# A change to a kernel

A Trainium2 kernel in Tile for eight cores. Each change is traced through the code before it is run; then its result is given, and at the end why.

## The inputs

From the reference program:

~~~python
D_MODEL = 1024
BATCH = 1
SEQ = 512
DEPTH = 2
RET_HEADS = 8
RET_DK = 64
RET_DV = 128
RET_CHUNK = 128
RET_THETA = 10000.0
DSA_HEADS = 8
DSA_DIM = 64
ROT_DIM = DSA_DIM // 4
ROPE_THETA = 500000.0
IDX_HEADS = 4
IDX_DIM = 64
TOPK_MAX = 256
Q_BLOCK = 128
RWKV_HEADS = 8
RWKV_DIM = 64
DECAY_LORA = 64
AAA_LORA = 64
GATE_LORA = 128
RWKV_GN_EPS = 64e-5
D_FF = 2816
RMS_EPS = 1e-6
NEG_INF = -1e30
N_BRANCH = 3
RET_WIDTH = RET_HEADS * RET_DV
DSA_WIDTH = DSA_HEADS * DSA_DIM
RWKV_WIDTH = RWKV_HEADS * RWKV_DIM
RET_SIZES = (RET_HEADS * RET_DK, RET_HEADS * RET_DK, RET_HEADS * RET_DV, RET_HEADS * RET_DV)
DSA_SIZES = (DSA_HEADS * DSA_DIM, DSA_DIM, DSA_DIM, IDX_HEADS * IDX_DIM, IDX_DIM, IDX_HEADS)
RWKV_SIZES = (RWKV_WIDTH, RWKV_WIDTH, RWKV_WIDTH, DECAY_LORA, AAA_LORA, GATE_LORA)
GATE_COLS = N_BRANCH * D_MODEL
GROUP_SIZES = (sum(RET_SIZES), sum(DSA_SIZES), sum(RWKV_SIZES), GATE_COLS)
N_IN = sum(GROUP_SIZES)
~~~

The reference program's inputs, by name, type and shape, before any split over the cores:

~~~text
x: bfloat16 [1, 512, 1024]
norm_ffa: bfloat16 [2, 1024]
ffa_w_in: bfloat16 [2, 1024, 5632]
ffa_w_out: bfloat16 [2, 2816, 1024]
norm_mix: bfloat16 [2, 1024]
w_in: bfloat16 [2, 1024, 8900]
rwkv_mu: bfloat16 [2, 1792]
rwkv_w0: bfloat16 [2, 512]
rwkv_w2: bfloat16 [2, 64, 512]
rwkv_a0: bfloat16 [2, 512]
rwkv_a2: bfloat16 [2, 64, 512]
rwkv_g2: bfloat16 [2, 128, 512]
rwkv_k_k: bfloat16 [2, 512]
rwkv_k_a: bfloat16 [2, 512]
rwkv_r_k: bfloat16 [2, 8, 64]
rwkv_ln_w: bfloat16 [2, 512]
rwkv_ln_b: bfloat16 [2, 512]
p_ret: bfloat16 [2, 1024, 1024]
p_dsa: bfloat16 [2, 512, 1024]
p_rwkv: bfloat16 [2, 512, 1024]
w_out: bfloat16 [2, 1024, 1024]
norm_ffb: bfloat16 [2, 1024]
ffb_w_in: bfloat16 [2, 1024, 5632]
ffb_w_out: bfloat16 [2, 2816, 1024]
norm_final: bfloat16 [1024]
~~~

## The kernel

This version passes the check below. Parts that the changes do not touch are left out, as marked.

~~~python
import numpy as np
import ml_dtypes
import concourse.bass as bass
from concourse import mybir
from concourse.kernels.custom_comms.mesh import tile_mesh_einops_device
BF = mybir.dt.bfloat16
F32 = mybir.dt.float32
AF = mybir.ActivationFunctionType
OP = mybir.AluOpType
AX = mybir.AxisListType
W8 = ("core_a", "core_b", "hbm")
G8 = [list(range(8))]
T, D, L = 512, 1024, 2
FS = 352
HT = 256
# ... lines 16 to 33 left out
def _tables():
# ... lines 35 to 46 left out
    S = np.concatenate([-rs.T, rs.T], 0)
    t["ropeC"] = np.concatenate([C, C * 0.125], 0).astype(bf)
    t["ropeS"] = np.concatenate([S, S * 0.125], 0).astype(bf)
# ... lines 50 to 56 left out
    S = np.zeros((64, T))
    C[0:8] = dc.T
    C[8:16] = dc.T
    S[0:8] = -ds_.T
    S[8:16] = ds_.T
    t["dsaC"] = np.concatenate([C, C], 0).astype(bf)
    t["dsaS"] = np.concatenate([S, S], 0).astype(bf)
# ... lines 64 to 82 left out
    lv = []
    for l in range(7):
        b = 1 << l
        lv.append(((i[:, None] // (2 * b) == i[None, :] // (2 * b)) & ((i[:, None] // b) % 2 == 1) & ((i[None, :] // b) % 2 == 0)).astype(np.float32))
    t["mL0"] = lv[0].astype(bf)
    t["mLT"] = np.concatenate([m.T for m in lv], 1).astype(bf)
# ... lines 89 to 91 left out
    names = ("mE", "mL0", "mLT", "permD", "permR", "dsaC", "dsaS", "ropeC", "ropeS", "i64z", "cent")
    cols, off = [], {}
    for n in names:
# ... lines 95 to 98 left out
        cols.append(v)
# ... lines 100 to 104 left out
def kernel(tc, ins, outs):
    nc = tc.nc
    V, A, PE, P, SP = nc.vector, nc.scalar, nc.tensor, nc.gpsimd, nc.sync
# ... lines 108 to 113 left out
    const = tc.sbuf_pool(name="const", bufs=1)
    wts = tc.sbuf_pool(name="wts", bufs=2)
    act = tc.sbuf_pool(name="act", bufs=1)
    one = tc.sbuf_pool(name="one", bufs=1)
    psA = tc.psum_pool(name="psA", bufs=3)
    psB = tc.psum_pool(name="psB", bufs=5)
    def gather(o, i, pat, stream):
        tile_mesh_einops_device(tc, o, i, repeat=pat, replica_groups=G8, stream=stream)
    def alltoall(o, i, pat, stream):
        tile_mesh_einops_device(tc, o, i, rearrange=pat, replica_groups=G8, stream=stream)
    with const as cp, wts as wp, act as ap, one as op_, psA as pa, psB as pb:
        def mmt(shape=(128, 2, HT), dt=F32):
            return pa.tile(list(shape), dt, name="mm", tag="mm")
        def hdt(shape, dt=F32):
            return pb.tile(list(shape), dt, name="hd", tag="hd")
# ... lines 129 to 135 stand in the diff
        SP.dma_start(out=ident[:], in_=tabs["identb"][:, :])
        identf = cp.tile([128, 128], F32, name="identf")
        A.dma_start(out=identf[:], in_=tabs["identf"][:, :])
        pvs = cp.tile([128, 2, 14], BF, name="pvs")
        P.memset(pvs[:], 0.0)
        for j, n in enumerate(("norm_ffa", "norm_mix", "norm_ffb")):
            A.dma_start(out=pvs[:, :, j : j + 1], in_=ins[n][:, :].rearrange("l p -> p l").unsqueeze(2))
        gfin = cp.tile([128, 1], BF, name="gfin")
        lora = cp.tile([128, 2, 64], BF, name="lora")
        g2w = cp.tile([128, 2, 64], BF, name="g2w")
        W = {}
        chain = []
        depth = [3]
        def ld(o, i):
# ... lines 150 to 153 left out
            chain.append(d)
        mu = ins["rwkv_mu"]
        def vec(eng, r0, r1, j, src):
            eng.dma_start(out=pvs[r0:r1, :, j : j + 1], in_=src.rearrange("l p -> p l").unsqueeze(2))
        def load_vecs():
# ... lines 159 to 165 left out
            A.dma_start(out=gfin[:], in_=ins["norm_final"][:].unsqueeze(1))
# ... lines 167 to 169 left out
        def load_fi(l, s):
            wi = wp.tile([128, 8, 2 * FS], BF, name="ffwi", tag="ffwi")
            src = ins["ff" + s + "_w_in"][l].rearrange("(k p) f -> p k f", p=128)
            for k in (0, 4):
                ld(wi[:, k : k + 4, 0:FS], src[:, k : k + 4, bass.ds(pid * FS, FS)])
                ld(wi[:, k : k + 4, FS : 2 * FS], src[:, k : k + 4, bass.ds(pid * FS + 8 * FS, FS)])
            W["ffi", l, s] = wi
        def load_fo(l, s):
            wo = wp.tile([128, 3, D], BF, name="ffwo", tag="ffwo", bufs=1)
            so = ins["ff" + s + "_w_out"][l]
            ld(wo[:, 0, :], so[0:128, :])
            ld(wo[:, 1, :], so[128:256, :])
            ld(wo[0:96, 2, :], so[256:352, :])
            W["ffo", l, s] = wo
        def load_mix(l):
            wm = wp.tile([128, 8, NCOL], BF, name="wm", tag="wm", bufs=1)
            src = ins["w_in"][l].rearrange("(k p) f -> p k f", p=128)
            def seg(dst, base, n, dyn=0):
                st = 8 if n <= 64 else (2 if n > 256 else 4)
                for k in range(0, 8, st):
                    if dyn:
                        ld(wm[:, k : k + st, dst : dst + n], src[:, k : k + st, bass.ds(pid * dyn + base, n)])
                    else:
                        ld(wm[:, k : k + st, dst : dst + n], src[:, k : k + st, base : base + n])
            R = 4036
# ... lines 195 to 199 left out
            seg(C_WA, R + 1536, 256)
            seg(C_DK, 3584, 64)
            seg(C_KI, 3968, 64)
            seg(C_R, R, 64, 64)
            seg(C_K, R + 512, 64, 64)
# ... lines 205 to 207 left out
            seg(C_V, R + 1024, 64, 64)
# ... lines 209 to 224 left out
            W["wm", l] = wm
            pr = wp.tile([128, 8, 128], BF, name="pr", tag="pr", bufs=1)
            pd = wp.tile([128, 4, 128], BF, name="pd", tag="pd", bufs=1)
            pw = wp.tile([64, 8, 128], BF, name="pw", tag="pw", bufs=1)
            wo = wp.tile([128, 8, 128], BF, name="wo", tag="wo", bufs=1)
# ... lines 230 to 232 left out
            ld(wo[:], ins["w_out"][l].rearrange("(k p) f -> p k f", p=128))
            W["pr", l], W["pd", l], W["pw", l], W["wo", l] = pr, pd, pw, wo
        load_fi(0, "a")
        load_fo(0, "a")
        ncol = sum(w for _, w in toff.values())
        big = cp.tile([128, ncol], BF, name="c_big")
        dynb = cp.tile([128, 512], BF, name="c_dynb")
        dynf = cp.tile([128, 528], F32, name="c_dynf")
# ... lines 241 to 249 left out
        ct = {k: big[:, o : o + w] for k, (o, w) in toff.items()}
        ct["cent"] = big[0:64, toff["cent"][0] : toff["cent"][0] + 64]
        ct["cbias"], ct["cscore"] = dynb[:, 0:256], dynb[:, 256:512]
        ct["decay"], ct["ownCS"] = dynf[:, 0:512], dynf[:, 512:528]
        onesb = cp.tile([128, 1], BF, name="onesb")
        V.memset(onesb[:], 1.0)
        mhalf = cp.tile([128, 4], F32, name="mhalf")
        V.memset(mhalf[:], -0.5)
        scanm = cp.tile([64, HT], F32, name="scanm")
# ... lines 259 to 261 left out
        xr = [cp.tile([128, HT], F32, name=f"xr{h}") for h in range(2)]
        for h in range(2):
            ps = hdt([128, 2, 128], BF)
            for j in range(2):
                PE.transpose(ps[:, j, :], xin[:, 2 * h + j, :], ident[:])
            V.tensor_copy(xr[h][:].rearrange("p (a b) -> p a b", a=2), ps[:])
        msgs = [cp.tile([128, HT + 6], BF, name=f"msg{h}") for h in range(2)]
        kT = cp.tile([65, T], BF, name="kT")
        vd = cp.tile([128, 4, 65], BF, name="vd")
        eL = cp.tile([64, 4, 129], F32, name="eL")
        sw = cp.tile([128, 2], F32, name="sw")
        for h in range(2):
            P.memset(msgs[h][:, 0:2], 0.0)
        P.memset(kT[64:65, :], 1.0)
        P.memset(vd[:, :, 64:65], 1.0)
        P.memset(eL[:, :, 0:1], 1.0)
        P.memset(sw[:, 1:2], 0.0)
        def rsq(o, i, n, scale, eps, floor=None):
            if floor is None:
                P.tensor_scalar(out=o, in0=i, scalar1=scale, scalar2=eps, op0=OP.mult, op1=OP.add)
            else:
                P.tensor_scalar(out=o, in0=i, scalar1=floor, scalar2=None, op0=OP.max)
            P.tensor_tensor(out=o, in0=o, in1=mhalf[:, 0:n], op=OP.pow)
        def send_a(h, g):
# ... lines 286 to 288 left out
            A.activation(m[:, 2 : HT + 2], xr[h][:], AF.Copy, scale=g)
            return m, sq
        def send_b(h, msq):
# ... lines 292 to 297 left out
            xg = ap.tile([128, 8, HT + 6], BF, name="xg", tag=f"xg{h}")
# ... lines 299 to 317 left out
        class Ffn:
# ... lines 319 to 327 left out
            def ev(self, j):
# ... lines 329 to 332 left out
                th = ap.tile([128, HT], F32, name="fth", tag="fth", bufs=2)
                A.activation(th[0:m, :], g[0:m, :], AF.Tanh, scale=0.5)
                u = ap.tile([128, HT], F32, name="fu", tag="fu", bufs=2)
                V.tensor_tensor(out=u[0:m, :], in0=ps[0:m, 1, :], in1=rb[0:m, :], op=OP.mult)
                V.tensor_tensor(out=u[0:m, :], in0=u[0:m, :], in1=g[0:m, :], op=OP.mult)
                a = ap.tile([128, HT], BF, name="fa", tag=f"fa{j}", bufs=2)
                V.scalar_tensor_tensor(out=a[0:m, :], in0=th[0:m, :], scalar=1.0, in1=u[0:m, :], op0=OP.add, op1=OP.mult)
                self.acts.append((a, m))
            def out(self, b):
                if b == 0:
                    self.snd = ap.tile([128, 8, HT], BF, name="snd", tag="snd", bufs=2)
                ps = hdt([128, 2, HT])
                for q in range(2):
                    d = 2 * b + q
                    for k in range(3):
                        a, m = self.acts[k]
                        PE.matmul(ps[:, q, :], self.wo[0:m, k, 128 * d : 128 * d + 128], a[0:m, :], start=(k == 0), stop=(k == 2))
                if b % 2:
                    A.activation(self.snd[:, 2 * b : 2 * b + 2, :], ps[:], AF.Copy)
                else:
                    V.tensor_copy(self.snd[:, 2 * b : 2 * b + 2, :], ps[:])
            def a2a(self):
                self.rcv = ap.tile([128, 8, HT], BF, name="rcv", tag="rcv", bufs=2)
                alltoall(self.rcv[:], self.snd[:], "R p S f -> S p R f", f"h{self.h}")
            def sum(self):
                h = self.h
                ps = hdt([128, HT])
                for r in range(8):
                    PE.matmul(ps[:], ident[:], self.rcv[:, r, :], start=(r == 0), stop=(r == 7))
                V.scalar_tensor_tensor(out=xr[h][:], in0=ps[:], scalar=0.25, in1=xr[h][:], op0=OP.mult, op1=OP.add)
        ET = mybir.EngineType
        def ffns(stages):
            if True:
                pend = None
                for l, s, gn in stages:
                    f0 = Ffn(l, s, 0)
                    rt0 = stat_a(f0.xg, 0)
# ... lines 370 to 385 left out
                    rt1 = stat_a(f1.xg, 1)
# ... lines 387 to 411 left out
                def t0():
                    p_[0].sum()
                    if p_[1] is not None:
                        hold.append(send_a(1, p_[1]))
# ... lines 416 to 418 left out
        def mixer(l, tail, g2):
            xgs = [xs[0], None]
            wm = W["wm", l]
# ... lines 422 to 424 left out
            V.tensor_scalar(out=om[:], in0=pf[:], scalar1=-1.0, scalar2=1.0, op0=OP.mult, op1=OP.add)
# ... lines 426 to 428 left out
            V.tensor_scalar(out=ka1[:], in0=pf[:, 10:11], scalar1=-0.5, scalar2=1.0, op0=OP.mult, op1=OP.add)
            rkm = op_.tile([64, 64], BF, name="rkm", tag="rkm")
            V.tensor_copy(rkm[:], pf[0:64, 11:12].to_broadcast([64, 64]))
            xo = op_.tile([128, 8, 128], BF, name="xo", tag="xo")
            def norm(h, rb, ks=(0, 4)):
                xg = xgs[h]
                for k in ks:
                    x_ = xg[:, k : k + 4, 2 : HT + 2]
                    V.tensor_tensor(out=x_, in0=x_, in1=rb[:].unsqueeze(1).to_broadcast([128, 4, HT]), op=OP.mult)
            def own(h):
                xg = xgs[h]
                if h:
                    P.tensor_copy(xg[:, :, 1:2], xgs[0][:, :, HT + 1 : HT + 2])
                for d in range(2):
                    V.tensor_copy(xo[:, :, 64 * d + 32 * h : 64 * d + 32 * h + 32], xg[:, :, bass.ds(pidv * 32 + 2, 32)])
            def projF(c0, h, prev=0):
                ps = mmt((128, HT + prev))
                for k in range(8):
                    PE.matmul(ps[:], wm[:, k, c0 : c0 + 128], xgs[h][:, k, 2 - prev : HT + 2], start=(k == 0), stop=(k == 7))
# ... lines 448 to 453 left out
            def rope(c0, h, perm, C, S, o0, o1):
                ps = projF(c0, h)
                k0 = ap.tile([128, HT], BF, name="dk0", tag="dk0", bufs=2)
                A.activation(k0[:], ps[:], AF.Copy)
# ... lines 458 to 460 left out
                t1 = ap.tile([128, HT], BF, name="dk1", tag="dk1")
                V.tensor_tensor(out=t1[:], in0=k0[:], in1=C[:, sl(h)], op=OP.mult)
                t2 = ap.tile([128, HT], BF, name="dk2", tag="dk2")
                V.tensor_tensor(out=t2[:], in0=p2[:], in1=S[:, sl(h)], op=OP.mult)
                V.tensor_tensor(out=o0, in0=t1[0:64, :], in1=t2[0:64, :], op=OP.add)
                V.tensor_tensor(out=o1, in0=t1[64:128, :], in1=t2[64:128, :], op=OP.add)
            def dsa_k(h):
                return rope(C_DK, h, ct["permD"], ct["dsaC"], ct["dsaS"], kT[0:64, sl(h)], kiT[:, sl(h)])
            def shift_a(ps, mucol, n):
                tmp = ap.tile([128, HT], F32, name="tsm", tag="tsm", bufs=2)
                A.activation(tmp[0:n, :], ps[0:n, 1 : HT + 1], AF.Copy, scale=om[0:n, mucol : mucol + 1])
                return tmp
            def shift_b(dst, ps, tmp, mucol, a, b):
                V.scalar_tensor_tensor(out=dst, in0=ps[a:b, 0:HT], scalar=pf[a:b, mucol : mucol + 1], in1=tmp[a:b, :], op0=OP.mult, op1=OP.add)
            rS = op_.tile([64, T], F32, name="rS", tag="rS")
# ... lines 476 to 479 left out
            AR = op_.tile([64, 4, 2, 128], BF, name="AR", tag="AR")
# ... lines 481 to 484 left out
            E2 = op_.tile([128, 4, 2, 128], BF, name="E2", tag="E2")
            BKT = op_.tile([128, 4, 2, 64], BF, name="BKT", tag="BKT")
            WUr = op_.tile([128, 4, 128], BF, name="WUr", tag="WUr")
            WU = op_.tile([128, 4, 128], BF, name="WU", tag="WU")
# ... lines 489 to 495 stand in the diff
                wa = ap.tile([128, HT], BF, name="wa", tag="wa")
                tmp = shift_a(ps, 4, 128)
                shift_b(wa[:], ps, tmp, 4, 0, 128)
                A.activation(wa[0:64, :], wa[0:64, :], AF.Tanh)
# ... lines 500 to 503 left out
                shift_b(rS[:, s], ps, tmp, 3, 0, 64)
# ... lines 505 to 517 left out
                tw = ap.tile([64, HT], F32, name="tw", tag="tw")
                A.activation(tw[:], pl[:], AF.Tanh, bias=hf[0:64, 7:8], scale=0.5)
                ta = ap.tile([64, HT], F32, name="ta", tag="ta")
                A.activation(ta[:], pl2[:], AF.Tanh, bias=hf[0:64, 8:9], scale=0.5)
                lw = ap.tile([64, HT], F32, name="lw", tag="lw")
                c0 = -0.5 * float(np.exp(-0.5))
                V.tensor_scalar(out=lw[:], in0=tw[:], scalar1=c0, scalar2=c0, op0=OP.mult, op1=OP.add)
                Lc = ap.tile([64, HT], F32, name="Lc", tag="Lc")
                V.tensor_tensor_scan(out=Lc[:], data0=scanm[:], data1=lw[:], initial=0.0, op0=OP.mult, op1=OP.add)
                enL = ap.tile([64, HT], F32, name="enL", tag="enL")
                A.activation(enL[:], Lc[:], AF.Exp, scale=-1.0)
                A.activation(eL[:, 2 * h : 2 * h + 2, 1:129], Lc[:].rearrange("p (c t) -> p c t", c=2), AF.Exp)
                yield
                pk = hdt([64, HT])
                for j in range(2):
# ... lines 533 to 539 stand in the diff
                P.tensor_tensor(out=Kh[:, s], in0=kh[:], in1=enL[:], op=OP.mult)
                V.scalar_tensor_tensor(out=ta[:], in0=ta[:], scalar=1.0, in1=kk[:], op0=OP.add, op1=OP.mult)
# ... lines 542 to 548 stand in the diff
                ps = projF(C_V, h, 1)
                tmp = shift_a(ps, 6, 64)
                shift_b(vv[0:64, s], ps, tmp, 6, 0, 64)
                A.activation(vv[64:128, s], ps[64:128, 1 : HT + 1], AF.Copy)
                yield
                pt2 = hdt([128, 2, 128], BF)
                for j in range(2):
                    PE.transpose(pt2[:, j, :], vv[:, HT * h + 128 * j : HT * h + 128 * j + 128], ident[:])
                A.activation(vT[:, 2 * h : 2 * h + 2, :], pt2[:, :, 0:64], AF.Copy)
                A.activation(vd[:, 2 * h : 2 * h + 2, 0:64], pt2[:, :, 64:128], AF.Copy)
            def rwkv_g(h, deps):
# ... lines 560 to 565 left out
                P.tensor_scalar(out=sgl[:, s], in0=gl[:], scalar1=0.5, scalar2=0.5, op0=OP.mult, op1=OP.add)
                yield
                for d in deps:
                    fin(d)
                pg = hdt([64, HT])
                PE.matmul(pg[:], g2w[:, l, :], sgl[:, s], start=True, stop=True)
                A.activation(gR[:, s], pg[:], AF.Copy)
                pbn = hdt([64, HT])
                PE.matmul(pbn[:], rkm[:], rk_[:, s], start=True, stop=True)
# ... lines 575 to 581 stand in the diff
                p3 = hdt([128, 2, 128])
                for j, c in enumerate(cs_):
                    ar = AR[:, c, :, :].rearrange("p a t -> p (a t)")
                    PE.matmul(p1[:, j, :], Bh[:, ch(c)], ar, start=True, stop=True)
                for j, c in enumerate(cs_):
                    PE.matmul(p3[:, j, :], AR[:, c, 0, :], Bh[:, ch(c)], start=True, stop=True)
                e1 = E1[:, 2 * h : 2 * h + 2, :, :].rearrange("p c a t -> p c (a t)")
                mE = ct["mE"][:].unsqueeze(1).to_broadcast([128, 2, 256])
                V.tensor_tensor(out=e1, in0=p1[:], in1=mE, op=OP.mult)
# ... lines 591 to 606 stand in the diff
            def rwkv_b2(h):
                cs_ = (2 * h, 2 * h + 1)
                p2 = hdt([128, 2, 256])
                for j, c in enumerate(cs_):
                    ar = AR[:, c, :, :].rearrange("p a t -> p (a t)")
                    PE.matmul(p2[:, j, :], Kh[:, ch(c)], ar, start=True, stop=True)
                e2 = E2[:, 2 * h : 2 * h + 2, :, :].rearrange("p c a t -> p c (a t)")
                V.tensor_tensor(out=e2, in0=p2[:], in1=ct["mE"][:].unsqueeze(1).to_broadcast([128, 2, 256]), op=OP.mult)
                yield
                pt = hdt([128, 2, 4, 64], BF)
                for j, c in enumerate(cs_):
                    PE.transpose(pt[:, j, 0, :], Bh[:, ch(c)], ident[0:64, 0:64])
                    PE.transpose(pt[:, j, 1, :], Kh[:, ch(c)], ident[0:64, 0:64])
                    PE.transpose(pt[:, j, 2, :], AR[:, c, 0, :], ident[0:64, 0:64])
                A.activation(BKT[:, 2 * h : 2 * h + 2, :, :], pt[:, :, 0:2, :], AF.Copy)
                A.activation(WUr[:, 2 * h : 2 * h + 2, 0:64], pt[:, :, 2, :], AF.Copy)
                pav = hdt([128, 2, 64])
# ... lines 624 to 634 stand in the diff
            def inv_x(h, lv, P1):
                X = Xs[h]
                Xn = ap.tile([128, 2, 2, 128], BF, name="X", tag=f"X{h}", bufs=2)
                if lv < 6:
                    p0 = hdt([128, 2, 128])
                    PE.matmul(p0[:], ident[:], X[:, 0, :, :], start=True, stop=False)
                    for j in range(2):
# ... lines 642 to 650 stand in the diff
                X = Xs[h]
                pwu = hdt([128, 2, 128])
                for j, c in enumerate(cs_):
                    PE.matmul(pwu[:, j, :], X[:, 1, j, :], WUr[:, c, :], start=True, stop=True)
                A.activation(WU[:, 2 * h : 2 * h + 2, :], pwu[:], AF.Copy)
# ... lines 656 to 661 left out
                V.tensor_tensor(out=QcT[:, 2 * h : 2 * h + 2, :], in0=pq[:, 0, :, :], in1=identf[0:64, 0:64].unsqueeze(1).to_broadcast([64, 2, 64]), op=OP.add)
                for j, c in enumerate(cs_):
                    A.activation(Nc[:, c, :], pq[:, 1, j, :], AF.Copy, scale=eL[:, c, 128:129])
# ... lines 665 to 667 left out
                V.tensor_tensor(out=Rt[:, sl(h)].rearrange("p (c t) -> p c t", c=2), in0=prt[:], in1=AR[:, 2 * h : 2 * h + 2, 1, :], op=OP.add)
                yield
                if dep is not None:
                    for _ in range(4 - dep.n):
# ... lines 672 to 678 left out
            def rwkv_s(c):
                if c == 0:
                    St[0] = Nc[:, 0, :]
                else:
                    p_s = hdt([64, 64])
                    PE.matmul(p_s[:], QcT[:, c, :], St[0], start=True, stop=True)
                    Sn = ap.tile([64, 64], F32, name="Sn", tag="Sn", bufs=2)
                    V.scalar_tensor_tensor(out=Sn[:], in0=p_s[:], scalar=eL[:, c, 128:129], in1=Nc[:, c, :], op0=OP.mult, op1=OP.add)
                    St[0] = Sn[:]
                Sb = ap.tile([64, 64], BF, name="Sb", tag="Sb", bufs=3)
                A.activation(Sb[:], St[0], AF.Copy)
                Sb4[c + 1] = Sb
            def rwkv_y(h):
                s = sl(h)
                py = hdt([64, HT])
                for j, c in enumerate((2 * h, 2 * h + 1)):
                    o = py[:, 128 * j : 128 * j + 128]
                    PE.matmul(o, WU[:, c, 64:128], E1[:, c, 1, :], start=True, stop=False)
# ... lines 697 to 716 stand in the diff
                pk = hdt([64, HT])
                for j in range(2):
                    PE.matmul(pk[:, 128 * j : 128 * j + 128], yn[:, j : j + 1].to_broadcast([128, 64]), identf[:], start=True, stop=True)
                V.tensor_tensor(out=yc[:], in0=yc[:], in1=pk[:], op=OP.mult)
# ... lines 721 to 733 stand in the diff
                th_ = ap.tile([128, HT], F32, name="fth", tag="fth", bufs=2)
                A.activation(th_[:], ps[:], AF.Tanh, scale=0.5)
                sg = ap.tile([128, HT], F32, name="sg", tag=f"sg{h}")
                V.scalar_tensor_tensor(out=sg[:], in0=th_[:], scalar=1.0, in1=ps[:], op0=OP.add, op1=OP.mult)
                sgs[h] = sg
                yield
                yield from rope(C_RQ, h, ct["permR"], ct["ropeC"], ct["ropeS"], qr[:, sl(h)], kr[:, sl(h)])
# ... lines 741 to 745 left out
                A.activation(vr[:, 2 * h : 2 * h + 2, :], ps[:], AF.Copy)
            def ret_b(h):
# ... lines 748 to 751 left out
                for b in range(nb):
                    i0 = max(128 * b, HT * h)
                    n = HT * h + HT - i0
                    pss = hdt([128, HT])
                    PE.matmul(pss[:, 0:n], kr[:, 128 * b : 128 * b + 128], qr[:, i0 : i0 + n], start=True, stop=True)
                    em = ap.tile([128, HT], BF, name="em", tag="em", bufs=3)
                    V.tensor_tensor(out=em[:, 0:n], in0=pss[:, 0:n], in1=ct["decay"][:, i0 - 128 * b : i0 - 128 * b + n], op=OP.mult)
                    ems.append((em, n))
# ... lines 760 to 763 left out
                            PE.matmul(po[:, HT - n : HT], vr[:, q, :], em[:, 0:n], start=(q == 0), stop=(q == nb - 1))
                osq = ap.tile([128, HT], BF, name="osq", tag="osq")
                A.activation(osq[:], po[:], AF.Square)
                V.scalar_tensor_tensor(out=sg[:], in0=sg[:], scalar=0.5, in1=po[:], op0=OP.mult, op1=OP.mult)
                yield
# ... lines 769 to 775 stand in the diff
                pk = hdt([128, HT])
                for j in range(2):
                    PE.matmul(pk[:, 128 * j : 128 * j + 128], on[:, j : j + 1].to_broadcast([128, 128]), identf[:], start=True, stop=True)
# ... lines 779 to 787 stand in the diff
                    ps = projF(C_GATE + 128 * b, h)
                    A.activation(gth[:, b, sl(h)], ps[:], AF.Tanh, scale=0.5)
                    yield
            qT = op_.tile([65, T], BF, name="qT", tag="qT")
            sc = op_.tile([128, HT], F32, name="sc", tag="sc")
# ... lines 793 to 795 left out
            def ropeq(QA, n, tg):
                cs = ct["ownCS"]
                cob = cs[0:64, 0:8].unsqueeze(1).to_broadcast([64, n, 8])
                sib = cs[0:64, 8:16].unsqueeze(1).to_broadcast([64, n, 8])
# ... lines 800 to 805 left out
                V.tensor_tensor(out=QA[:, :, 8:16], in0=r[2][:], in1=r[3][:], op=OP.add)
            def dsa_qa():
# ... lines 808 to 811 left out
                A.activation(QA[:], psq[:].rearrange("p (j d) -> p j d", d=64), AF.Copy)
# ... lines 813 to 815 left out
                for j in range(8):
                    PE.transpose(pst[:, j, :], QA[:, j, :], ident[0:64, 0:64])
                A.activation(qT[0:64, :], pst[:].rearrange("p a b -> p (a b)"), AF.Copy)
            def dsa_q():
# ... lines 820 to 823 left out
                A.activation(QI[:], psi[0:64, 0:256].rearrange("p (j d) -> p j d", d=64), AF.Copy)
# ... lines 825 to 829 left out
                for j in range(4):
                    PE.transpose(pst[:, j, :], QI[:, j, :], ident[0:64, 0:64])
                qiT = op_.tile([64, 4, 64], BF, name="qiT", tag="qiT")
                A.activation(qiT[:], pst[:], AF.Copy)
                for hp in range(2):
                    yield
                    ps = hdt([128, 2, HT])
                    for q in range(2):
                        for kh in range(2):
                            PE.matmul(ps[64 * kh : 64 * kh + 64, q, :], qiT[:, 2 * hp + q, :], kiT[:, HT * kh : HT * kh + HT], start=True, stop=True)
                    rl = ap.tile([128, 2, HT], F32, name="rl", tag="rl")
                    A.activation(rl[:], ps[:], AF.Relu)
                    for q in range(2):
                        hh = 2 * hp + q
                        V.scalar_tensor_tensor(out=sc[:], in0=rl[:, q, :], scalar=wo_[:, hh : hh + 1], in1=(ct["cscore"] if hh == 0 else sc[:]), op0=OP.mult, op1=OP.add)
            def topk():
                for r in range(16):
                    src = sc if r == 0 else scw
                    V.max(out=srt[:, 8 * r : 8 * r + 8], in_=src[:])
                    if r < 15:
                        V.match_replace(out=scw[:], in_to_replace=srt[:, 8 * r : 8 * r + 8], in_values=src[:], imm_value=-3e30)
                    yield
                srs = op_.tile([128, 128], F32, name="srs", tag="srs")
                A.activation(srs[0:64, :], srt[64:128, :], AF.Copy)
# ... lines 854 to 858 left out
                V.tensor_reduce(out=th[:], in_=mm_[:], axis=AX.X, op=OP.min)
                gt = op_.tile([128, HT], BF, name="gt", tag="gt")
                cnt = op_.tile([128, 1], F32, name="cnt", tag="cnt")
                V.tensor_scalar(out=gt[:], in0=sc[:], scalar1=th[:], scalar2=0.0, op0=OP.is_gt, op1=OP.add, accum_out=cnt[:])
# ... lines 863 to 867 left out
                V.tensor_tensor_scan(out=cum[:], data0=onesb[:, 0:1].to_broadcast([128, HT]), data1=eq[:], initial=0.0, op0=OP.mult, op1=OP.add)
                V.tensor_copy(sw[64:128, 1:2], cum[0:64, HT - 1 : HT])
                need = op_.tile([128, 1], F32, name="need", tag="need")
                V.tensor_scalar(out=need[:], in0=cnt[:], scalar1=-1.0, scalar2=128.0, op0=OP.mult, op1=OP.add)
# ... lines 872 to 874 left out
                V.tensor_tensor(out=gt[:], in0=gt[:], in1=eq[:], op=OP.add)
                V.scalar_tensor_tensor(out=mb[:], in0=gt[:], scalar=BIG, in1=ct["cbias"], op0=OP.mult, op1=OP.add)
            ydgs = [None]
            def attend():
                mx = op_.tile([128, 4], F32, name="mx", tag="mx")
                for a in range(4):
                    ps = hdt([128, 512])
                    PE.matmul(ps[:], qT[0:64, 128 * a : 128 * a + 128], kT[0:64, :], start=True, stop=False)
                    for kh in range(2):
                        PE.matmul(ps[:, HT * kh : HT * kh + HT], ct["i64z"][:, 512 * kh : 512 * kh + 128], mb[:], start=False, stop=(kh == 1))
                    V.reduce_max(out=mx[:, a : a + 1], in_=ps[:], axis=AX.X)
# ... lines 886 to 890 left out
                for a in range(4):
                    PE.matmul(pmx[:, 128 * a : 128 * a + 128], nmx[:, a : a + 1], ident[:], start=True, stop=True)
                A.activation(qT[64:65, :], pmx[:], AF.Copy)
                pT = ap.tile([128, 4, 512], BF, name="pT", tag="xg0")
                for c in range(4):
                    yield
                    ps = hdt([128, 512])
                    PE.matmul(ps[:], mb[:, 128 * (c % 2) : 128 * (c % 2) + 128], ct["i64z"][:, 512 * (c // 2) : 512 * (c // 2) + 512], start=True, stop=False)
# ... lines 899 to 908 left out
                V.tensor_tensor(out=yd[:], in0=pav[:, :, 0:64], in1=rec[:].to_broadcast([128, 4, 64]), op=OP.mult)
                yield
                pyt = hdt([64, 4, 128], BF)
                for a in range(4):
                    PE.transpose(pyt[:, a, :], yd[:, a, :], ident[:])
# ... lines 914 to 921 stand in the diff
                mg = ap.tile([128, HT], F32, name="mg", tag=f"sg{h}")
                ps = mmt((128, HT))
                for r in range(8):
                    PE.matmul(ps[:], W["pr", l][:, r, :], yr[h][:, r, :], start=(r == 0), stop=(r == 7))
                V.scalar_tensor_tensor(out=mg[:], in0=gth[:, 0, sl(h)], scalar=1.0, in1=ps[:], op0=OP.add, op1=OP.mult)
                mgs[h] = mg
                yield
            def mrg_d(h):
                ps = mmt((128, HT))
                for a in range(4):
                    PE.matmul(ps[:].rearrange("p (r t) -> p r t", r=8), W["pd", l][:, a, :], ydgs[0][:, :, a, h, :], start=(a == 0), stop=(a == 3))
                m3 = ap.tile([128, HT], F32, name="m3", tag="fu", bufs=2)
                V.scalar_tensor_tensor(out=m3[:], in0=gth[:, 1, sl(h)], scalar=1.0, in1=ps[:], op0=OP.add, op1=OP.mult)
                V.tensor_tensor(out=mgs[h][:], in0=mgs[h][:], in1=m3[:], op=OP.add)
                yield
            def mrg_w(h):
                ps = mmt((128, HT))
                for r in range(8):
# ... lines 940 to 953 stand in the diff
                xs[h] = send_b(h, msq)
            class Ch:
                def __init__(self, g, *deps):
                    self.g, self.deps, self.on, self.done, self.n = g, deps, False, False, 0
                def step(self):
                    if not self.on:
                        self.on = True
                        for d in self.deps:
                            fin(d)
# ... lines 963 to 968 left out
            def fin(g):
                while not g.done:
                    g.step()
            def mixrun(seq):
                for g in seq:
                    g.step()
            rt0 = stat_a(xgs[0], 0)
            rb0 = stat_b(rt0, 0)
            norm(0, rb0)
# ... lines 978 to 983 stand in the diff
            i0, i1 = Ch(rwkv_b1(0), a0), Ch(rwkv_b1(1), a1)
            b0, b1 = Ch(rwkv_b2(0), a0, v0), Ch(rwkv_b2(1), a1, v1)
            gg0, gg1 = Ch(rwkv_g(0, (a0, v0))), Ch(rwkv_g(1, (a1, v1)))
            c0 = Ch(rwkv_c(0, None), i0, b0)
            c1 = Ch(rwkv_c(1, c0), i1, b1)
            ra0, ra1 = Ch(ret_a(0)), Ch(ret_a(1))
            rb_0, rb_1 = Ch(ret_b(0), ra0), Ch(ret_b(1), ra0, ra1)
            q = Ch(dsa_q(), dk0, dk1)
            qa = Ch(dsa_qa())
            t = Ch(topk(), q)
            at = Ch(attend(), t, qa, v0, v1)
            ga0, ga1 = Ch(gates(0)), Ch(gates(1))
            mixrun([a0, dk0])
            rt1 = stat_a(xgs[1], 1)
            mixrun([a0])
# ... lines 999 to 1022 stand in the diff
                probe(tc, l, dict(locals(), xr=xr))
        gvs = []
        for l in range(L):
            gv = cp.tile([128, 3], F32, name=f"gv{l}")
            V.tensor_copy(gv[:], pvs[:, l, 0:3])
            gvs.append(gv)
# ... lines 1029 to 1032 left out
        gff = cp.tile([128, 1], F32, name="gff")
# ... lines 1034 to 1041 left out
        for h in range(2):
            m = ap.tile([128, 2, 128 + 2], BF, name="fmsg", tag="fmsg")
            xb = ap.tile([128, HT], BF, name="xb", tag="xb")
            A.activation(xb[:], xr[h][:], AF.Copy, scale=gff[:])
# ... lines 1046 to 1051 left out
            for j in range(2):
                PE.transpose(pt[:, j, :], xb[:, 128 * j : 128 * j + 128], ident[:])
            V.tensor_copy(m[:, :, 0:128], pt[:])
            V.tensor_copy(m[:, :, 128:129], ps[:].unsqueeze(2))
            V.tensor_tensor(out=m[:, :, 129:130], in0=ps[:].unsqueeze(2), in1=m[:, :, 128:129], op=OP.subtract)
            fg = ap.tile([128, 8, 2, 130], BF, name="xg", tag=f"xg{h}")
            gather(fg[:].rearrange("p r a f -> p r (a f)"), m[:].rearrange("p a f -> p (a f)"), "R p f -> S p R f", f"h{h}")
            ss = ap.tile([128, 2], F32, name="ss", tag=f"ss{h}")
            for j in range(2):
                V.tensor_reduce(out=ss[:, j : j + 1], in_=fg[:, :, j, 128:130], axis=AX.XY, op=OP.add)
            rt = ap.tile([128, 2], F32, name="rt", tag=f"rt{h}")
            rsq(rt[:], ss[:], 2, 1.0 / D, EPS)
            for j in range(2):
                ot = ap.tile([128, 8, 128], BF, name="ot", tag="snd", bufs=2)
                if j:
                    A.activation(ot[:], fg[:, :, j, 0:128], AF.Copy, scale=rt[:, j : j + 1])
# ... lines 1068 to 1071 left out
~~~

## The check

Each version is built for the chip and then run in the instruction-level simulator with its race detector on. The run must end, and the outputs must be finite and agree with the reference within bounds. A version can fail by a data race, a semaphore race, a deadlock, NaN or inf, wrong values, a read of memory that it has not written, or a refusal by the build. The simulator fills memory that was never written with NaN and refuses most reads of bytes that still belong to an earlier tile. Tile gives a tile its slot at its first write; tiles of one tag take their slots in the order in which the code first writes them, while other ready work may be reordered; a deadlock over slots is found when the kernel is built.

## Change 1, to the kernel above

~~~diff
--- before.py
+++ after.py
@@ -129,7 +129,7 @@
         warm = cp.tile([128, 1], F32, name="warm")
         V.memset(warm[:], 0.0)
         A.activation(warm[:], warm[:], AF.Tanh)
-        xin = cp.tile([128, 4, 128], BF, name="xin")
+        xin = ap.tile([128, 4, 128], BF, name="xin", tag="rl")
         SP.dma_start(out=xin[:], in_=ins["x"][0, :, :].rearrange("(a p) d -> p a d", p=128))
         ct = {}
         ident = cp.tile([128, 128], BF, name="identb")
@@ -489,7 +489,6 @@
             QcT = op_.tile([64, 4, 64], F32, name="QcT", tag="QcT")
             Nc = op_.tile([64, 4, 64], F32, name="Nc", tag="Nc")
             Rt = op_.tile([64, T], BF, name="Rt", tag="Rt")
-            yw = [None, None]
             def rwkv_a(h):
                 s = sl(h)
                 ps = projF(C_WA, h, 1)
@@ -533,7 +532,7 @@
                     PE.matmul(pk[:, 128 * j : 128 * j + 128], kn[:, j : j + 1].to_broadcast([128, 64]), identf[:], start=True, stop=True)
                 kk = ap.tile([64, HT], F32, name="kk", tag="kk")
                 V.scalar_tensor_tensor(out=kk[:], in0=kS[:, s], scalar=pf[0:64, 9:10], in1=pk[:], op0=OP.mult, op1=OP.mult)
-                tk = ap.tile([64, HT], F32, name="tk", tag="tk")
+                tk = ap.tile([64, HT], F32, name="tk", tag="lw")
                 A.activation(tk[:], ta[:], AF.Identity, bias=ka1[0:64, :], scale=hf[0:64, 10:11])
                 kh = ap.tile([64, HT], F32, name="kh", tag="kh")
                 P.tensor_tensor(out=kh[:], in0=kS[:, s], in1=tk[:], op=OP.mult)
@@ -542,7 +541,7 @@
                 V.scalar_tensor_tensor(out=Bh[:, s], in0=ta[:], scalar=0.5, in1=enL[:], op0=OP.mult, op1=OP.mult)
                 c3 = lambda t: t.rearrange("p (c t) -> p c t", c=2)
                 V.scalar_tensor_tensor(out=AR[:, 2 * h : 2 * h + 2, 0, :], in0=c3(kk[:]), scalar=-1.0, in1=eL[:, 2 * h : 2 * h + 2, 0:128], op0=OP.mult, op1=OP.mult)
-                V.tensor_tensor(out=AR[:, 2 * h : 2 * h + 2, 1, :], in0=c3(rS[:, s]), in1=eL[:, 2 * h : 2 * h + 2, 1:129], op=OP.mult)
+                P.tensor_tensor(out=AR[:, 2 * h : 2 * h + 2, 1, :], in0=c3(rS[:, s]), in1=eL[:, 2 * h : 2 * h + 2, 1:129], op=OP.mult)
                 P.tensor_tensor(out=rk_[:, s], in0=rS[:, s], in1=kh[:], op=OP.mult)
             def rwkv_v(h):
                 s = sl(h)
@@ -575,7 +574,7 @@
                 V.tensor_tensor(out=bon[:, s], in0=pbn[:], in1=vv[0:64, s], op=OP.mult)
             ch = lambda c: slice(128 * c, 128 * c + 128)
             idb = ident[:].unsqueeze(1).to_broadcast([128, 2, 128])
-            Xs, ATs = [None, None], [None, None]
+            Xs = [None, None]
             def rwkv_b1(h):
                 cs_ = (2 * h, 2 * h + 1)
                 p1 = hdt([128, 2, 256])
@@ -591,16 +590,20 @@
                 X = ap.tile([128, 2, 2, 128], BF, name="X", tag=f"X{h}", bufs=2)
                 V.tensor_tensor(out=X[:, 0, :, :], in0=p3[:], in1=ct["mL0"][:].unsqueeze(1).to_broadcast([128, 2, 128]), op=OP.mult)
                 P.tensor_tensor(out=X[:, 0, :, :], in0=X[:, 0, :, :], in1=idb, op=OP.add)
-                AT = ap.tile([128, 7, 2, 128], BF, name="ATl", tag="snd", bufs=2)
                 at = E1[:, 2 * h : 2 * h + 2, 0, :]
-                for lv in range(7):
-                    eng = V if lv < 2 else P
-                    eng.tensor_tensor(out=AT[:, lv, :, :], in0=at, in1=ct["mLT"][:, 128 * lv : 128 * lv + 128].unsqueeze(1).to_broadcast([128, 2, 128]), op=OP.mult)
-                V.tensor_tensor(out=X[:, 1, :, :], in0=AT[:, 0, :, :], in1=idb, op=OP.add)
-                Xs[h], ATs[h] = X, AT
+                def mk(lv, eng):
+                    AT = ap.tile([128, 2, 128], BF, name="ATl", tag=f"AT{h}", bufs=3)
+                    eng.tensor_tensor(out=AT[:], in0=at, in1=ct["mLT"][:, 128 * lv : 128 * lv + 128].unsqueeze(1).to_broadcast([128, 2, 128]), op=OP.mult)
+                    return AT
+                ats = [mk(0, V), mk(1, P)]
+                V.tensor_tensor(out=X[:, 1, :, :], in0=ats[0][:], in1=idb, op=OP.add)
+                ats.append(mk(2, P))
+                Xs[h] = X
                 yield
                 for lv in range(1, 7):
-                    P1 = inv_p(h, lv)
+                    P1 = inv_p(h, ats[lv])
+                    if lv + 2 < 7:
+                        ats.append(mk(lv + 2, P))
                     yield
                     inv_x(h, lv, P1)
                     yield
@@ -624,11 +627,11 @@
                 for j, c in enumerate(cs_):
                     PE.matmul(pav[:, j, :], E2[:, c, 0, :], vT[:, c, :], start=True, stop=True)
                 A.activation(WUr[:, 2 * h : 2 * h + 2, 64:128], pav[:], AF.Copy)
-            def inv_p(h, lv):
-                X, AT = Xs[h], ATs[h]
+            def inv_p(h, AT):
+                X = Xs[h]
                 pp1 = hdt([128, 2, 128])
                 for j in range(2):
-                    PE.matmul(pp1[:, j, :], AT[:, lv, j, :], X[:, 0, j, :], start=True, stop=True)
+                    PE.matmul(pp1[:, j, :], AT[:, j, :], X[:, 0, j, :], start=True, stop=True)
                 P1 = ap.tile([128, 2, 128], BF, name="P1", tag=f"P1{h}", bufs=2)
                 A.activation(P1[:], pp1[:], AF.Copy)
                 return P1
@@ -642,9 +645,10 @@
                         PE.matmul(p0[:, j, :], X[:, 1, j, :], P1[:, j, :], start=False, stop=(j == 1))
                     A.activation(Xn[:, 0, :, :], p0[:], AF.Copy)
                 p1 = hdt([128, 2, 128])
+                PE.matmul(p1[:], ident[:], X[:, 1, :, :], start=True, stop=False)
                 for j in range(2):
-                    PE.matmul(p1[:, j, :], P1[:, j, :], X[:, 1, j, :], start=True, stop=True)
-                V.tensor_tensor(out=Xn[:, 1, :, :], in0=p1[:], in1=X[:, 1, :, :], op=OP.add)
+                    PE.matmul(p1[:, j, :], P1[:, j, :], X[:, 1, j, :], start=False, stop=(j == 1))
+                A.activation(Xn[:, 1, :, :], p1[:], AF.Copy)
                 Xs[h] = Xn
             def rwkv_c(h, dep):
                 cs_ = (2 * h, 2 * h + 1)
@@ -697,20 +701,20 @@
                     PE.matmul(o, vT[:, c, :], E2[:, c, 1, :], start=False, stop=(c == 0))
                     if c > 0:
                         PE.matmul(o, Sb4[c][:], Rt[:, ch(c)], start=False, stop=True)
-                yb = ap.tile([64, HT], BF, name="yb", tag="yb")
+                yb = ap.tile([64, HT], BF, name="yb", tag=("yb", "tw")[h])
                 A.activation(yb[:], py[:], AF.Copy)
                 yield
                 pc = hdt([64, HT])
                 PE.matmul(pc[:], ct["cent"], yb[:], start=True, stop=True)
-                ysq = ap.tile([64, HT], BF, name="ysq", tag="ysq")
+                ysq = ap.tile([64, HT], BF, name="ysq", tag=("ysq", "ta")[h])
                 A.activation(ysq[:], pc[:], AF.Square)
-                yc = ap.tile([64, HT], F32, name="yc", tag="kk")
+                yc = ap.tile([64, HT], F32, name="yc", tag=("kk", "kh")[h])
                 V.tensor_scalar(out=yc[:], in0=pc[:], scalar1=pf[0:64, 12:13], scalar2=None, op0=OP.mult)
                 yield
                 pn = hdt([128, 2])
                 for j in range(2):
                     PE.matmul(pn[:, j : j + 1], ysq[:, 128 * j : 128 * j + 128], onesb[0:64, :], start=True, stop=True)
-                yn = ap.tile([128, 2], F32, name="yn", tag="yn")
+                yn = ap.tile([128, 2], F32, name="yn", tag=f"yn{h}")
                 V.tensor_copy(yn[:], pn[:])
                 rsq(yn[:], yn[:], 2, 1.0 / 64, 64e-5)
                 yield
@@ -721,13 +725,10 @@
                 V.scalar_tensor_tensor(out=yc[:], in0=yc[:], scalar=pf[0:64, 13:14], in1=bon[:, s], op0=OP.add, op1=OP.add)
                 ym = ap.tile([64, HT], BF, name="ym", tag=f"ym{h}")
                 V.tensor_tensor(out=ym[:], in0=yc[:], in1=gR[:, s], op=OP.mult)
-                yg = ap.tile([64, 8, HT], BF, name="ygw", tag="rcv", bufs=2)
-                gather(yg[:], ym[:], "R p f -> S p R f", f"w{h}")
-                yw[h] = yg
+                ygather(2 + h, ym[:])
             qr = op_.tile([64, T], BF, name="qr", tag="qr")
             kr = op_.tile([64, T], BF, name="kr", tag="kr")
             vr = op_.tile([128, 4, 128], BF, name="vr", tag="vr")
-            yr = [None, None]
             sgs = [None, None]
             def ret_a(h):
                 ps = projF(C_RG, h)
@@ -769,7 +770,7 @@
                 pn = hdt([128, 2])
                 for j in range(2):
                     PE.matmul(pn[:, j : j + 1], osq[:, 128 * j : 128 * j + 128], onesb[:], start=True, stop=True)
-                on = ap.tile([128, 2], F32, name="on", tag="on")
+                on = ap.tile([128, 2], F32, name="on", tag=f"on{h}")
                 V.tensor_copy(on[:], pn[:])
                 rsq(on[:], on[:], 2, 1.0 / 128, EPS)
                 yield
@@ -779,9 +780,7 @@
                 ym = ap.tile([128, HT], BF, name="yrm", tag=f"yrm{h}")
                 V.tensor_tensor(out=ym[:], in0=sg[:], in1=pk[:], op=OP.mult)
                 yield
-                yg = ap.tile([128, 8, HT], BF, name="ygr", tag="snd", bufs=2)
-                gather(yg[:], ym[:], "R p f -> S p R f", f"r{h}")
-                yr[h] = yg
+                ygather(h, ym[:])
             gth = op_.tile([128, 3, T], BF, name="gth", tag="gth")
             def gates(h):
                 for b in range(3):
@@ -914,8 +913,7 @@
                 ydm = op_.tile([128, 4, 2, 32], BF, name="ydm", tag="ydm")
                 V.tensor_copy(ydm[0:64, :, :, :].rearrange("p a h t -> p a (h t)"), pyt[:, :, 0:64])
                 A.activation(ydm[64:128, :, :, :].rearrange("p a h t -> p a (h t)"), pyt[:, :, 64:128], AF.Copy)
-                ydg = ap.tile([128, 8, 4, 2, 32], BF, name="ydg", tag="xg1")
-                gather(ydg[:].rearrange("p r a h t -> p r (a h t)"), ydm[:].rearrange("p a h t -> p (a h t)"), "R p f -> S p R f", "d")
+                ygather(4, ydm[:].rearrange("p a h t -> p (a h t)"))
                 ydgs[0] = ydg
             mgs, mgbs = [None, None], [None, None]
             def mrg_r(h):
@@ -940,14 +938,15 @@
                     PE.matmul(ps[:], W["pw", l][:, r, :], yw[h][:, r, :], start=(r == 0), stop=(r == 7))
                 m2 = ap.tile([128, HT], F32, name="m2", tag="fg", bufs=2)
                 V.scalar_tensor_tensor(out=m2[:], in0=gth[:, 2, sl(h)], scalar=1.0, in1=ps[:], op0=OP.add, op1=OP.mult)
-                mm2 = ap.tile([128, HT], BF, name="mgb", tag=f"mgb{h}")
+                mm2 = ap.tile([128, HT], BF, name="mgb", tag=f"yrm{h}")
                 V.tensor_tensor(out=mm2[:], in0=mgs[h][:], in1=m2[:], op=OP.add)
-                mgg = ap.tile([128, 8, HT], BF, name="rcv", tag="rcv", bufs=2)
-                gather(mgg[:], mm2[:], "R p f -> S p R f", f"h{h}")
+                mgg = mggs[h]
+                inc = mcc[0].remote_dma_broadcast_einops(mgg[:, :, 0:HT], mm2[:], remote_sem=mcc[1 + h], repeat="R p f -> S p R f")
+                mcc[0].wait_inc(mcc[1 + h], inc, acquire=[mgg[:, :, 0:HT]])
                 yield
                 ps = hdt([128, HT])
                 for r in range(8):
-                    PE.matmul(ps[:], W["wo", l][:, r, :], mgg[:, r, :], start=(r == 0), stop=(r == 7))
+                    PE.matmul(ps[:], W["wo", l][:, r, :], mgg[:, r, 0:HT], start=(r == 0), stop=(r == 7))
                 V.scalar_tensor_tensor(out=xr[h][:], in0=ps[:], scalar=0.5, in1=xr[h][:], op0=OP.mult, op1=OP.add)
                 msq = send_a(h, g2)
                 yield
@@ -978,6 +977,16 @@
             tail[0]()
             tail[1]()
             xgs[1] = xs[1]
+            yr = [ap.tile([128, 8, HT], BF, name="ygr", tag="snd", bufs=2) for _ in range(2)]
+            yw = [ap.tile([64, 8, HT], BF, name="ygw", tag="rcv", bufs=2) for _ in range(2)]
+            ydg = ap.tile([128, 8, 4, 2, 32], BF, name="ydg", tag="ydg")
+            youts = [yr[0][:], yr[1][:], yw[0][:], yw[1][:], ydg[:].rearrange("p r a h t -> p r (a h t)")]
+            cm = tc.collective(replica_groups=G8, shared_outs=youts, sems=5, stream="y")
+            cc = cm.__enter__()
+            ysem = list(cc.sems)
+            def ygather(i, src):
+                inc = cc.remote_dma_broadcast_einops(youts[i], src, remote_sem=ysem[i], repeat="R p f -> S p R f")
+                cc.wait_inc(ysem[i], inc, acquire=[youts[i]])
             own(0)
             dk0, dk1 = Ch(dsa_k(0)), Ch(dsa_k(1))
             a0, a1, v0, v1 = Ch(rwkv_a(0)), Ch(rwkv_a(1)), Ch(rwkv_v(0)), Ch(rwkv_v(1))
@@ -999,24 +1008,29 @@
             rb1 = stat_b(rt1, 1)
             norm(1, rb1)
             own(1)
-            mixrun([ra0, dk0, v0, gg0, a0, ra0, q, dk1, v0, a0, q, dk1, ga0, q, ra0, a1, q, i0, ra0])
-            mixrun([t, a1, i0, t, qa, i0, t, a1, i0, t, v1, i0, t, a1, i0, t, ra1, i0, t, i1, i0, t, b0, i0, i1, t, v1, ra1, i0, i1, t, b1, i0, i1, t, qa, b0, ra1, i0, i1, t, b1, ra1, i0, i1])
+            mixrun([ra0, dk0, v0, gg0, a0, q, dk1, ra0, a0, q, dk1, ga0, a1, q, v0, ga0, a1, q, i0])
+            mixrun([t, a1, t, v1, t, ra0, t, a1, ga0, t, i1, t, b0, t, qa, b0, v1, t, b1])
+            mixrun([i0, i1, t, qa, i0, i1, t, ra0, i0, i1, t, b1, ra1, i0, i1, t, ra1, i0, i1, t, gg1, i0, i1, t, ra1, i0, i1, t, rb_0, ra1, i0, i1, t, i0, i1, t])
+            fin(t)
+            mixrun([at, i0, i1, rb_0, at, i0, i1, at, i0, i1])
             fin(i0)
-            mixrun([t, rb_0, c0, i1, t, rb_0, c0, i1, t, rb_1, i1, t, c0, rb_1, i1, t, rb_0, i1, c0, t])
-            fin(t)
-            mixrun([at, gg0, i1, at, c0, at, gg1, i1, at, c0, at, ga0, i1, at, c0, rb_0, at, i1, ga0, at, rb_1, c0, at, i1, ga1, at, c1, rb_1, at, gg1, c1, at, rb_0, ga1])
+            fin(i1)
+            mixrun([c0, at, c0, c1, ga1, at, c0, c1, gg0, at, c0, rb_0, gg1, at, c0, c1, ga1, at, c0, rb_0, c1, at, c0, rb_0, c1, at, c0, c1, rb_1, at, c1, ga1, rb_1, at, rb_1])
             fin(at)
             fin(c0)
-            mixrun([c1, rb_1, c1, rb_1, ga1, c1, rb_1, c1])
+            fin(rb_0)
+            fin(c1)
+            fin(rb_1)
+            cm.__exit__(None, None, None)
+            mggs = [ap.tile([128, 8, HT + 6], BF, name="mgg", tag=f"xg{h}") for h in range(2)]
+            cm2 = tc.collective(replica_groups=G8, shared_outs=[mggs[h][:, :, 0:HT] for h in range(2)], sems=2, stream="m")
+            cc2 = cm2.__enter__()
+            mcc = [cc2] + list(cc2.sems)
             mr0, md0, mw0 = Ch(mrg_r(0), ga0, rb_0), Ch(mrg_d(0), at), Ch(mrg_w(0), gg0, c0)
             mr1, md1, mw1 = Ch(mrg_r(1), ga1, rb_1), Ch(mrg_d(1), at), Ch(mrg_w(1), gg1, c1)
-            fin(i1)
-            fin(gg1)
-            mixrun([mr0, c1, md0, mw0, c1])
-            fin(rb_1)
-            fin(c1)
-            mixrun([mr1, md1, mw0, mw1])
-            fin(mw0)
+            mixrun([mr0, md0, mw0, mr1, md1, mw1])
+            cm2.__exit__(None, None, None)
+            mixrun([mw0, mw0, mw0, mw1])
             fin(mw1)
             if probe:
                 ydg = ydgs[0]
~~~

### Trace

1. Inventory in diff order.
 - `xin` moves from pool `const` to `act`, tag `rl`.
 - `tk` takes tag `lw`.
 - The second `AR` product moves from `V` to `P`.
 - The seven-level `ATl` tile in tag `snd` becomes one [128,2,128] tile per level, tag `AT{h}`, bufs=3.
 - `inv_x` adds X through `ident` in PSUM and evacuates on `A`.
 - `yb`, `ysq`, `yc` use other tags for h=1. `yn` and `on` are split by h.
 - Five gathers become `ygather(i, src)` in one open collective with `sems=5`. `ydg` gets its own tag.
 - `mm2` takes `yrm{h}`. The merge gathers become a second collective into `mggs`, tags `xg{h}`.
 - The `mixrun` lists are rewritten.

2. `xin` is 4*128*2 = 1024 bytes. `rl` is 2*256*4 = 2048. Its DMA writes it, and the four start transposes are its printed readers. The first `rl` comes in `dsa_q`, long after. Closed.

3. Does `tk` in tag `lw` wait on itself? `lw` is last read by `V.tensor_tensor_scan(... data1=lw[:])`, before the yield that precedes `pk`. `tk` is written after it. The remaining danger is a1 writing `lw` before a0 has read its `tk`. Before the first a1 step, a0 is stepped in `[a0, dk0]`, in `[a0]`, and twice in the first long list: four steps, the number the old lists also gave before a1. `tw`, `ta`, `lw` therefore keep their turn order.

4. Is the `P.tensor_tensor` into `AR` legal? `rS` and `eL` are SBUF float32 and `AR` is SBUF bf16, so GpSimd touches no PSUM. `eL[..., 1:129]` is written by the `Exp` on `A`, and column 0 by the memset at start. The neighbouring Pool ops write `Kh` and `rk_`, which are different tiles. Consumers of `AR` on `PE` get their waits from Tile. Closed.

5. AT ring, three slots per h. Levels 0, 1, 2 take slots 0, 1, 2. Level 0 is read by the `X[:, 1]` add. Trip lv=1: `inv_p` reads level 1, then `mk(3)` takes slot 0, whose reader is already issued. Trip lv=4: `inv_p` reads `ats[4]` in slot 1, then `mk(6)` takes slot 0, held by level 3 and read in trip 3. Trips 5 and 6 make nothing. `ats[lv]` exists on every trip. `at` is a view of `E1`, which nothing rewrites in the layer. No cycle.

6. Accumulation in `inv_x`. `PE.matmul(p1[:], ident[:], X[:, 1, :, :], start=True, stop=False)` writes 256 fp32 columns, 1 KiB, one bank. Both following matmuls have `start=False` on columns 0:128 and 128:256. The Trainium skill says a first matmul clears the written bits of the bank and sets those it writes, so both add. The result is X + P1ᵀX, the old sum, taken to bf16 once as before. `A` may read this fp32 PSUM tile and write SBUF. Closed with correct values.

7. Could the h=1 tags clash? `yb` in `tw`, `ysq` in `ta`, `yc` in `kh` come in rwkv_y(1), after a1 has finished through i1's dependency. `kh`'s last reader is the `rk_` product in a1. h=0 uses `yb`, `ysq`, `kk`, so the two halves can now interleave. Each is safe.

8. Is `bon`/`gR` written before rwkv_y reads it? `rwkv_g` prints one yield; lines 560 to 565 are left out. gg0 is stepped twice: in the first long list, and after three c0 steps in the last one. The old order placed its second step after four c0 steps. gg1 has its second step after two c1 steps. rwkv_y(0) has to pass all of rwkv_c's yields plus three of its own before reading `bon`. The printed lines show no early read.

9. Does c1 overtake the state chain? Steps run c0, c0, c1, c0, c1, gg0, c0, rb_0, gg1, c0, c1. At c1's third step, c0 has five. `range(4 - dep.n)` is then empty if `n` counts steps. Lines 672 to 678 are left out. The printed guard is on exactly this order.

10. `pT` takes tag `xg0`; are all readers of the old `xg0` issued before it? `gates(0)` has three projections; ga0 is stepped twice in list one and once in list two. ra0 is stepped four times, and rb_0 finishes it before `at` starts. v0, a0 and gg0's projection are earlier. Yes. For `xg1`: ga1 appears three times before `mggs`, and a1, v1, ra1 are complete by then. No reader of an old `xg` is left behind the new tile.

11. Other rings. ra0 finishes its four steps before ra1, so `dk0` with two slots holds at most dk1's and ra0's `k0`. `em` has three slots: rb_0 gets five steps before rb_1's first, which is less interleaving than before. `sg{h}` is reused by `mg` only after `fin(rb_0)` and `fin(rb_1)`.

12. First collective. `yr` takes both `snd` slots and `yw` both `rcv` slots, after `tail[0]()` and `tail[1]()`, so the previous FFN buffers have had their reads issued. `ATl` and `mgg` no longer use those tags, so nothing printed asks for a third slot while five outputs are open. Indices: retention 0 and 1, RWKV 2 and 3, DSA 4. Each has its own semaphore, used once per layer, so no increment can meet another output's wait. `acquire=[youts[i]]` covers what `mrg_*` later reads. All five sends lie before `cm.__exit__`: `fin(at)`, `fin(c0)`, `fin(rb_0)`, `fin(c1)`, `fin(rb_1)`.

13. Second collective. `mcc[1 + h]` gives one semaphore each. The sends happen in the first steps of mw0 and mw1, before `cm2.__exit__`. Only columns 0:HT are written and only `mgg[:, r, 0:HT]` is read. `mm2` in `yrm{h}` follows the retention send, whose collective is exited before. `send_b` asks for `xg0` in mw0's third step, after the `wo` matmuls of step two. mw0 gets a fourth step when it has three segments; lines 963 to 968 are left out, and an exhausted generator only raises its stop again. The collective's inner ordering is not printed.

14. Names. `attend` no longer assigns `ydg`, so it resolves to the enclosing `mixer` local, set before any chain steps. `yr`, `yw`, `mggs`, `mcc` are likewise set before use. Removed `ATs` and the `mgb` tag have no printed reader.

15. Space: AT +3072, `ydg` +4096, less `xin` 1024, `tk` 1024, `mgb` 1024, gives about +4 KiB per partition. The total cannot be formed from the printed lines.

16. Weighing: no fault follows from a printed line. The riskiest access is the remote write into reused `snd`/`rcv`/`xg` slots, closed by `shared_outs`, `acquire=[youts[i]]` and, for `xg`, `acquire=[mgg[:, :, 0:HT]]`. Residual risk lies in a slot cycle hidden in omitted lines, and in space. The forecast is a version that runs through with right values.

Verdict before the run: it passes the check (chance of passing: 74 in 100).

### Result

The version passed the check.

## Why change 1 passed

A near version deadlocked:

~~~text
concourse.bass_interp.DeadlockException: Deadlock detected!
Tile wm_203 (needed by I-204, InstDMACopy from kernel.py::150) is waiting for a slot of tag 'wm' (without tag= or offset=, a tile's tag is its name) of pool 'wts' (bufs=1); all of that tag's slots are held by wm_145.
Tile yc_1669 (needed by I-1670, InstTensorScalarPtr from kernel.py::712) is waiting for a slot of tag 'kk' of pool 'act' (bufs=1); all of that tag's slots are held by yc_1636.
[cut]
~~~

From that version to this one:

~~~diff
--- before.py
+++ after.py
@@ -702,12 +702,12 @@
                     if c > 0:
                         PE.matmul(o, Sb4[c][:], Rt[:, ch(c)], start=False, stop=True)
-                yb = ap.tile([64, HT], BF, name="yb", tag="yb")
+                yb = ap.tile([64, HT], BF, name="yb", tag=("yb", "tw")[h])
                 A.activation(yb[:], py[:], AF.Copy)
                 yield
                 pc = hdt([64, HT])
                 PE.matmul(pc[:], ct["cent"], yb[:], start=True, stop=True)
-                ysq = ap.tile([64, HT], BF, name="ysq", tag="ysq")
+                ysq = ap.tile([64, HT], BF, name="ysq", tag=("ysq", "ta")[h])
                 A.activation(ysq[:], pc[:], AF.Square)
-                yc = ap.tile([64, HT], F32, name="yc", tag="kk")
+                yc = ap.tile([64, HT], F32, name="yc", tag=("kk", "kh")[h])
                 V.tensor_scalar(out=yc[:], in0=pc[:], scalar1=pf[0:64, 12:13], scalar2=None, op0=OP.mult)
                 yield
@@ -715,5 +715,5 @@
                 for j in range(2):
                     PE.matmul(pn[:, j : j + 1], ysq[:, 128 * j : 128 * j + 128], onesb[0:64, :], start=True, stop=True)
-                yn = ap.tile([128, 2], F32, name="yn", tag="yn")
+                yn = ap.tile([128, 2], F32, name="yn", tag=f"yn{h}")
                 V.tensor_copy(yn[:], pn[:])
                 rsq(yn[:], yn[:], 2, 1.0 / 64, 64e-5)
@@ -771,5 +771,5 @@
                 for j in range(2):
                     PE.matmul(pn[:, j : j + 1], osq[:, 128 * j : 128 * j + 128], onesb[:], start=True, stop=True)
-                on = ap.tile([128, 2], F32, name="on", tag="on")
+                on = ap.tile([128, 2], F32, name="on", tag=f"on{h}")
                 V.tensor_copy(on[:], pn[:])
                 rsq(on[:], on[:], 2, 1.0 / 128, EPS)
~~~

The place most likely to break is the one-slot `kk` ring under the new interleaving. The new lists alternate `c0` and `c1` while both `rwkv_y` tails run, so the `yc` of h=1 can be first written before the `yc` of h=0 has had its last use in `ym`. `yc` stays live over two yields: it is written after `pc`, multiplied by `pk` and read again by the `ym` product.

The line that keeps it right is `yc = ap.tile([64, HT], F32, name="yc", tag=("kk", "kh")[h])`. It gives each half its own slot; `kk` and `kh` are free by then because `rwkv_a(1)` has ended.

The near version had `tag="kk"` for both. Its message names this: tile `yc_1669` waits for the slot of `kk`, bufs=1, held by `yc_1636`. Tiles of one tag take slots in code order, and the holder's remaining reads are written later than the waiter's first write; likely they stand behind it on a queue, so neither moves. The `wm` line probably follows from that stall, as the next layer's weights wait for the old `wm` to be released.

The same hunk splits `yb` and `ysq`, and two others split `yn` and `on`; the message shown names none of these.

The trace in hindsight. Steps 7 and 12 carried the forecast. Step 7 saw that `yc` of the two halves "can now interleave" and closed it by the split tags, the place where the near version deadlocked, though it did not say that one shared slot would deadlock. Step 9 holds: at c1's third step, "c0 has five". Recounted from `[c0, at, c0, c1, ga1, at, c0, c1, gg0, at, c0, rb_0, gg1, at, c0, c1, ...]`, c0 has been stepped five times by then, so the count stands. Step 8 says the old order placed gg0's second step "after four c0 steps"; the old lists give c0 four times before `[at, gg0, ...]`, so that count stands too. Steps 8, 9 and 13 rested partly on left-out lines. The result settles the open doubts over space and slot cycles for the checker; the chip is not run.

To carry over. When a reordered schedule interleaves two halves of a generator, list each tile that lives across a yield and check that its tag has a slot for each half in flight, or that its last read is written before the other half's first write.
